# A change to a kernel

A Trainium2 kernel in raw Bass. Each change is traced through the code before it is run; then its result is given, and at the end why.

## The inputs

From the reference program:

~~~python
D_MODEL = 1024
BATCH = 1
SEQ = 256
DEPTH = 2
GRID_W = 64
CTX_LEN = 256
N_MIXERS = 3
MOD_CHUNKS = 6
NORM_EPS = 1e-6
SGU_CHUNK = 128
SGU_WIDTH = 2 * D_MODEL
SGU_GROUPS = 8
SGU_GROUP_DIM = SGU_WIDTH // SGU_GROUPS
POOL_WINDOWS = (2, 4, 8, 16)
POOL_WIDTH = D_MODEL
POOL_GROUPS = len(POOL_WINDOWS)
POOL_GROUP_DIM = POOL_WIDTH // POOL_GROUPS
HEAD_DIM = 128
N_Q_HEADS = D_MODEL // HEAD_DIM
N_KV_HEADS = 2
Q_PER_KV = N_Q_HEADS // N_KV_HEADS
AXIS_DIM = HEAD_DIM // 2
ROPE_THETA = 10000.0
ATTN_BLOCK = 128
PEER_HEADS = 8
PEER_KEYS = 128
PEER_EXPERTS = PEER_KEYS * PEER_KEYS
PEER_TOPK = 16
PEER_QDIM = 256
PEER_HALF = PEER_QDIM // 2
PEER_CHUNK = 128
kernel_name = 'hybrid_diffusion_sgu_pool_gqa_peer'
_drawn_inputs = setup_inputs
def setup_inputs(seed: int = 0) -> dict:
    key = jax.random.key(seed)
    ks = iter(jax.random.split(key, 32))
    def nrm(shape, scale):
        return jax.random.normal(next(ks), shape, jnp.float32) * scale
    d = D_MODEL
    n_sgu = len(range(0, DEPTH, N_MIXERS))
    n_pool = len(range(1, DEPTH, N_MIXERS))
    n_attn = len(range(2, DEPTH, N_MIXERS))
    qkv_w = (N_Q_HEADS + 2 * N_KV_HEADS) * HEAD_DIM
    return {
        'x': nrm((BATCH, SEQ, d), 1.0),
        'c': nrm((BATCH, d), 1.0),
        'ctx': nrm((BATCH, CTX_LEN, d), 1.0),
        'c_ctx': nrm((d,), 1.0),
        'ada_w': nrm((DEPTH, d, MOD_CHUNKS * d), 0.5 * d ** -0.5),
        'ada_b': nrm((DEPTH, MOD_CHUNKS * d), 0.02),
        'norm1_g': 1.0 + nrm((DEPTH, d), 0.05),
        'norm2_g': 1.0 + nrm((DEPTH, d), 0.05),
        'sgu_w_in': nrm((n_sgu, d, 2 * SGU_WIDTH), d ** -0.5),
        'sgu_v_gain': 1.0 + nrm((n_sgu, SGU_WIDTH), 0.05),
        'sgu_w_s': nrm((n_sgu, SGU_GROUPS, SGU_CHUNK, SGU_CHUNK), SGU_CHUNK ** -0.5),
        'sgu_b_s': 1.0 + nrm((n_sgu, SGU_GROUPS, SGU_CHUNK), 0.05),
        'sgu_w_out': nrm((n_sgu, SGU_WIDTH, d), SGU_WIDTH ** -0.5),
        'pool_w_in': nrm((n_pool, d, POOL_WIDTH), d ** -0.5),
        'pool_w_grp': nrm((n_pool, POOL_GROUPS, POOL_GROUP_DIM, POOL_GROUP_DIM), POOL_GROUP_DIM ** -0.5),
        'pool_scale': 1.0 + nrm((n_pool, POOL_WIDTH), 0.05),
        'pool_w_out': nrm((n_pool, POOL_WIDTH, d), POOL_WIDTH ** -0.5),
        'attn_w_qkv': nrm((n_attn, d, qkv_w), d ** -0.5),
        'attn_q_gain': 1.0 + nrm((n_attn, HEAD_DIM), 0.05),
        'attn_k_gain': 1.0 + nrm((n_attn, HEAD_DIM), 0.05),
        'attn_w_o': nrm((n_attn, N_Q_HEADS * HEAD_DIM, d), (N_Q_HEADS * HEAD_DIM) ** -0.5),
        'peer_w_q': nrm((DEPTH, d, PEER_HEADS * PEER_QDIM), d ** -0.5),
        'peer_k1': nrm((DEPTH, PEER_HEADS, PEER_KEYS, PEER_HALF), PEER_HALF ** -0.5),
        'peer_k2': nrm((DEPTH, PEER_HEADS, PEER_KEYS, PEER_HALF), PEER_HALF ** -0.5),
        'peer_u': nrm((DEPTH, PEER_EXPERTS, d), d ** -0.5),
        'peer_v': nrm((DEPTH, PEER_EXPERTS, d), PEER_HEADS ** -0.5),
        'final_gain': 1.0 + nrm((d,), 0.05),
    }
def setup_inputs(seed=0):
    import zlib
    import numpy as np
    out = dict(_drawn_inputs(seed))
    spreads = {}
    factors = {'norm2_g': 2.966, 'sgu_v_gain': 4.01, 'sgu_b_s': 4.168, 'pool_scale': 4.04}
    for name, (base, spread) in spreads.items():
        noise = np.random.default_rng([zlib.crc32(name.encode()), seed]).standard_normal(out[name].shape)
        drawn = base * np.exp(spread * noise) if base else spread * noise
        out[name] = __import__('jax').numpy.asarray(drawn.astype(out[name].dtype))
    for name, factor in factors.items():
        out[name] = (out[name] * factor).astype(out[name].dtype)
    return out
~~~

## The kernel

This version passes the check below. Parts that the changes do not touch are left out, as marked.

~~~python
from contextlib import ExitStack
import concourse.bass as bass
import numpy as np
from concourse import mybir
P = 128
D = 1024
KT = D // P
T = 256
TT = T // P
LAYERS = 2
CHUNKS = 6
EPS = 1e-6
SGU_W = 2048
SGU_FT = SGU_W // P
SGU_G = 8
HEADS = 8
KEYS = 128
TOPK = 16
HK = HEADS * TOPK
PG = 4
PAD = 8
EXP_TILES = KEYS
RAW = 4
BANKS = 4
HALF = 512
BAND = KEYS // 2
GRP = 8
NGRP = T // GRP
PAIRS = NGRP // 2
POOL_ORDER = [6, 7, 4, 5, 2, 3, 0, 1]
STREAM = [("w_v", 0, 16), ("w_u", 0, 16), ("w_out", 0, 16), ("w_q", 0, 16), ("u", 0, EXP_TILES), ("v", 0, EXP_TILES),
          ("p_in", 1, 8), ("p_out", 1, 8), ("w_q", 1, 16), ("u", 1, EXP_TILES), ("v", 1, EXP_TILES)]
BASE = {}
TOTAL = 0
# ... lines 35 to 37 left out
def build(nc, xt_d, c_d, ada_d, adab_d, n1_d, n2_d, fg_d, w_in_d, vg_d, ws_d, bs_d, w_out_d, p_in_d, p_grp_d,
          ps_d, p_out_d, w_q_d, k1_d, k2_d, u_d, v_d, out_d):
    fp32, f32r, bf16, u32 = mybir.dt.float32, mybir.dt.float32r, mybir.dt.bfloat16, mybir.dt.uint32
    ALU, ACT, AX = mybir.AluOpType, mybir.ActivationFunctionType, mybir.AxisListType
# ... lines 42 to 49 left out
    with ctx:
        def sb(name, shape, dt=fp32, at=None):
            return (at or ctx).enter_context(nc.sbuf_tensor(name, shape, dt))
        def sem(name):
            return ctx.enter_context(nc.semaphore(name))
        XT = sb("XT", [P, KT, T])
# ... lines 56 to 86 left out
        ps = sb("ps", [P, KT])
# ... lines 88 to 100 left out
        with ExitStack() as mix:
            UV = sb("UV", [P, 32, T], at=mix)
            gH = sb("gH", [P, SGU_FT, T], f32r, at=mix)
            gL = sb("gL", [P, SGU_FT, T], f32r, at=mix)
# ... lines 105 to 110 left out
            Z = sb("Z", [P, KT, PAD + T + PAD], at=mix)
# ... lines 112 to 128 left out
            acc_v = sb("acc_v", [P, 5, D], at=ad)
        with ExitStack() as tk:
            sb("under_topk", [P, 80 * T], at=tk)
            S = sb("S", [P, TT, 2 * HEADS, KEYS], at=tk)
# ... lines 133 to 136 left out
            C = sb("C", [P, HEADS, TOPK * TOPK], at=tk)
            M = sb("M", [P, HK // 2, TOPK], bf16, at=tk)
# ... lines 139 to 143 left out
        with ExitStack() as rr:
            R = sb("R", [P, EXP_TILES, T], at=rr)
# ... lines 146 to 148 left out
        ring = [ctx.enter_context(nc.psum_tensor(f"ring{b}", [P, 512], fp32)) for b in range(BANKS)]
        O = [ctx.enter_context(nc.psum_tensor(f"O{b}", [P, 512], fp32)) for b in range(4)]
# ... lines 151 to 162 left out
        s_modp = sem("s_modp")
# ... lines 164 to 170 left out
        s_pe = sem("s_pe")
        s_bank_a = sem("s_bank_a")
        s_bank_v = sem("s_bank_v")
# ... lines 174 to 188 left out
        s_gf = sem("s_gf")
        s_gH = sem("s_gH")
        s_gL = sem("s_gL")
        s_sc = sem("s_sc")
        s_scc = sem("s_scc")
        s_diff = sem("s_diff")
        s_exp = sem("s_exp")
        s_sel = sem("s_sel")
        s_selT = sem("s_selT")
        s_eq = sem("s_eq")
        s_one = sem("s_one")
        s_grid = sem("s_grid")
        s_gated = sem("s_gated")
        s_gH2 = sem("s_gH2")
        s_gL2 = sem("s_gL2")
        s_oc_a = sem("s_oc_a")
        s_oc_v = sem("s_oc_v")
        s_ot = sem("s_ot")
        s_pooled = sem("s_pooled")
        s_pg = sem("s_pg")
        s_late = sem("s_late")
        s_vstep = sem("s_vstep")
        s_out = sem("s_out")
        block = ctx.enter_context(nc.Block())
        def pool_bank(n):
            return O[n % 4]
        def score_bank(b, tt):
            return O[2 * (b % 2) + tt]
        def modcol(layer, chunk, j=0, n=KT):
            at = (layer * CHUNKS + chunk) * KT + j
            return mod[:, at:at + n]
        first_loads = [(csT[:, :], c_d), (adab[:, :], adab_d), (n1[:, :], n1_d)]
        small_loads = [(n2[:, :], n2_d), (fg[:, :], fg_d), (vg[:, :], vg_d), (ps[:, :], ps_d), (bs[:, :, :], bs_d),
                       (ws[:, :, :], ws_d)]
        FIRST, SMALL = 16 * len(first_loads), 16 * len(small_loads)
        NORMS = 2 * LAYERS + 1
        ADA_FRONT, ADA_U0, ADA_V0, ADA_U1 = 2 * KT, 5 * KT, 6 * KT, 11 * KT
        ADA_U = (ADA_U0, ADA_U1)
        ADA_END = 12 * KT
        ADA_SLOTS = tuple(s for s in range(12) if s % 3 < 2)
        ADA_W_V = tuple(t for t in range(16) if t % 4 < 3)
        ADA_W_OUT = (4, 5, 7, 8)
        V_LO, V_HI = BAND, 124
        W_V, W_U, W_OUT = BASE["w_v", 0], BASE["w_u", 0], BASE["w_out", 0]
        ACT_EVACS = 32
        ACT_PER_LAYER = 16 + EXP_TILES
        SEARCH = 48
        HALVES = (0, BASE["p_in", 1] - BASE["u", 0])
        BY_POOL = (BASE["u", 0], BASE["u", 1] - SEARCH)
        WHOLE = (BASE["u", 0] + SEARCH, BASE["u", 1] + SEARCH - (BASE["p_in", 1] - BASE["u", 0] - SEARCH))
        @block.sync
        def _(sp):
            def load(src, base, i, s, first=False):
                if not first:
                    sp.wait_ge(s_pe, 4 * i + (base + s - 3))
                tile = src[s] if first else src[ds(4 * i + s, 1)]
                sp.dma_start(raw[s % RAW][:, :], tile).then_inc(s_raw[s % RAW], 16)
            def load_ada(place, m):
                sp.wait_ge(s_acc, m - len(place) + 1)
                sp.dma_start(place[m % len(place)][:, :], ada_d[m]).then_inc(s_ada[m % 4], 16)
            def load_ada_v(x, k):
                sp.wait_ge(s_acc, KT * x + (ADA_V0 + k - 3))
                sp.dma_start(ada_v[k % 4][:, :], ada_d[ds(KT * x + (ADA_V0 + k), 1)]).then_inc(s_ada[k % 4], 16)
# ... lines 252 to 275 left out
            for t in range(16):
                load(stream_dram["w_out", 0], W_OUT, t // 4, t % 4)
                if t in ADA_W_OUT:
                    if t == ADA_W_OUT[0]:
                        sp.wait_ge(s_gf, SGU_FT)
                    load_ada(ada_o, m)
                    m += 1
# ... lines 283 to 314 left out
        def _(pool):
# ... lines 316 to 319 left out
            pool.iota(iota[:, :], [[1, KEYS]], base=0, channel_multiplier=0,
                      allow_small_or_imprecise_dtypes=True).then_inc(s_const, 1)
            pool.wait_ge(s_const, 5)
            pool.affine_select(out=ident[:, :], in_=ident[:, :], compare_op=ALU.not_equal, fill=1.0, base=0,
                               pattern=[[-1, P]], channel_multiplier=1).then_inc(s_const, 1)
            def low_second(layer, base, i, s):
                pool.wait_ge(s_h, 4 * i + (base + s + 1))
                nc.gpsimd.tensor_tensor(wL[s % RAW][:, HALF:], raw[s % RAW][:, HALF:], wH[s % RAW][:, HALF:].bitcast(fp32),
                                        ALU.subtract).then_inc(s_l1, 1)
            pool.wait_ge(s_acc, ADA_FRONT)
            def low_whole(base, i, s):
                pool.wait_ge(s_h, 4 * i + (base + s + 1))
                nc.gpsimd.tensor_tensor(wL[s % RAW][:, :], raw[s % RAW][:, :], wH[s % RAW][:, :].bitcast(fp32),
                                        ALU.subtract).then_inc(s_low_p, 1)
            for layer in range(LAYERS):
                base, end = (0, BASE["p_in", 1])[layer], BASE["u", layer]
# ... lines 336 to 341 left out
                if layer == 0:
                    pool.wait_ge(s_acc, ADA_U1)
                    pool.dma_start(UV[:, 0:8, :], p_grp_d).then_inc(s_late, 16)
                    pool.wait_ge(s_pe, BASE["v", 0] + 116)
                    pool.dma_start(keys[:, 0], k1_d[1]).then_inc(s_late, 16)
                    pool.dma_start(keys[:, 1], k2_d[1]).then_inc(s_late, 16)
        @block.scalar
        def _(act):
            def split_high(base, i, s):
                act.wait_ge(s_raw[s % RAW], 16 * i + (base + s) // 4 * 16 + 16)
                nc.scalar.activation(wH[s % RAW][:, :], raw[s % RAW][:, :], ACT.Copy).then_inc(s_h, 1)
            def ahead(base, i, s):
                split_high(base, i, s + 3)
            def square(j):
                return nc.scalar.activation(sq[:, j, :], XT[:, j, :], ACT.Square).then_inc(s_sq, 1)
            def root(n):
                act.wait_ge(s_ms, n + 1)
                nc.scalar.activation(std[:, :], O[0][:, 0:T], ACT.Sqrt, bias=eps[:, :]).then_inc(s_std, 1)
            def norm(n):
                root(n)
                if n == 0:
                    for s in range(3):
                        split_high(0, 0, s)
                    act.wait_ge(s_mod, 2)
                if n < NORMS - 1:
                    for k in range(KT):
                        act.wait_ge(s_xn, KT * n + k + 1)
                        nc.scalar.activation(hH[:, k, :], sq[:, k, :], ACT.Identity,
                                             bias=modcol(n // 2, 3 * (n % 2), k, 1)).then_inc(s_hH, 1)
            def gated_high(f, count):
                act.wait_ge(s_gf, count)
                nc.scalar.activation(gH[:, f, :], UV[:, SGU_FT + f, :], ACT.Copy).then_inc(s_gH, 1)
            def warm():
                nc.scalar.activation(tick[:, 6:7], eps[:, :], ACT.Gelu)
            def warm_root():
                nc.scalar.activation(tick[:, 6:7], eps[:, :], ACT.Sqrt)
# ... lines 378 to 386 left out
            for layer in range(LAYERS):
                if layer == 0:
                    warm()
                    with act.Fori(0, 16 // 4) as i:
                        for s in range(4):
                            ahead(W_V, i, s)
                            act.wait_ge(s_pe, 4 * i + (W_V + s + 1))
                            nc.scalar.activation(UV[:, ds(4 * i + (SGU_FT + s), 1), :], ring[s][:, 0:T], ACT.Gelu)\
                                .then_inc(s_bank_a, 1)
                    for t in range(16):
                        ahead(W_U, t // 4, t % 4)
                        act.wait_ge(s_pe, W_U + t + 1)
                        nc.scalar.activation(UV[:, t, :], ring[t % 4][:, 0:T], ACT.Gelu).then_inc(s_bank_a, 1)
                        if t < 8:
                            c, f = t // 4, t % 4
# ... lines 402 to 405 left out
                        if t == 8:
                            act.wait_ge(s_ssq, 1)
                            nc.scalar.activation(vstd[:, :], ssum[:, :], ACT.Sqrt, bias=eps[:, :], scale=1.0 / SGU_W)\
                                .then_inc(s_vstd, 1)
                        if t > 10:
                            for f in (2 * (t - 11), 2 * (t - 11) + 1):
                                gated_high(f, f + 1)
                    for f in range(10, SGU_FT):
                        gated_high(f, f + 1)
                    act.wait_ge(s_small, SMALL)
                    warm_root()
                    for j in range(KT):
                        for kk in range(2):
                            ahead(W_OUT, j // 2, 2 * (j % 2) + kk)
                        if j:
                            act.wait_ge(s_bank_v, 4 + j)
                            square(j - 1)
                    act.wait_ge(s_bank_v, 4 + KT)
                    square(KT - 1)
                else:
                    base = BASE["p_in", 1]
                    for j in range(KT):
                        ahead(base, j // 4, j % 4)
                    warm_root()
                    for f in range(KT):
                        gated_high(f, SGU_FT + f + 1)
                    base = BASE["p_out", 1]
                    for j in range(KT):
                        ahead(base, j // 4, j % 4)
                        if j:
                            act.wait_ge(s_bank_v, 4 + 16 + j)
                            square(j - 1)
                    act.wait_ge(s_bank_v, 4 + 16 + KT)
                    square(KT - 1)
                norm(2 * layer + 1)
                with act.Fori(0, 16 // 4) as i:
                    for s in range(4):
                        ahead(BASE["w_q", layer], i, s)
                        act.wait_ge(s_pe, 4 * i + (BASE["w_q", layer] + s + 1))
                        nc.scalar.activation(UV[:, ds(4 * i + s, 1), :], ring[s][:, 0:T], ACT.Copy)\
                            .then_inc(s_bank_a, 1)
                def experts(lo, hi):
                    with act.Fori(lo // 4, hi // 4) as i:
                        for s in range(4):
                            ahead(BASE["u", layer], i, s)
                            act.wait_ge(s_pe, 4 * i + (BASE["u", layer] + s + 1))
                            nc.scalar.activation(R[:, ds(4 * i + s, 1), :], ring[s][:, 0:T], ACT.Gelu)\
                                .then_inc(s_bank_a, 1)
# ... lines 454 to 459 left out
                def gelu(i, s):
                    row = R[:, ds(4 * i + (BAND + s), 1), :]
                    nc.scalar.activation(row, row, ACT.Gelu).then_inc(s_bank_a, 1)
                def wide_experts(lo, hi):
                    with act.Fori(lo // 4, hi // 4) as i:
                        for s in range(4):
                            if lo or s:
                                act.wait_ge(s_sum, 4 * i + (layer * BAND + s))
                            ahead(BASE["u", layer] + BAND, i, s)
                            if lo or s:
                                gelu(i, s - 1)
                            act.wait_ge(s_pe, 4 * i + (BASE["u", layer] + BAND + s + 1))
                            nc.scalar.activation(R[:, ds(4 * i + (BAND + s), 1), :], ring[s][:, T:2 * T], ACT.Copy)\
                                .then_inc(s_hl, 1)
# ... lines 474 to 479 left out
                def split_gated(i, s, first=False):
                    if not first:
                        act.wait_ge(s_pe, 4 * i + (BASE["v", layer] + s - 3))
                    nc.scalar.activation(gateH[s % 4][:, :], R[:, ds(4 * i + s, 1), :].rearrange("p a t -> p (a t)"),
                                         ACT.Copy).then_inc(s_gH2, 1)
                last = BAND // 4 - 1
                for s in range(4):
# ... lines 487 to 492 left out
                    ahead(BASE["u", layer] + BAND, last, s)
                    act.wait_ge(s_pe, BASE["u", layer] + BAND + 4 * last + s + 1)
                    nc.scalar.activation(R[:, BAND + 4 * last + s, :], ring[s][:, T:2 * T], ACT.Copy).then_inc(s_hl, 1)
                act.wait_ge(s_sum, BAND * (layer + 1))
                gelu(last, 3)
                base = BASE["v", layer]
                def ahead_gated(i, s):
                    split_gated(i, s + 3)
                    split_high(base, i, s + 3)
# ... lines 502 to 521 left out
                for tt in range(TT):
                    nc.scalar.activation(otok[:, tt, 0:512], O[2 * tt][:, :], ACT.Copy).then_inc(s_oc_a, 1)
                act.wait_ge(s_pe, base + EXP_TILES)
                nc.scalar.activation(otok[:, 1, 512:1024], O[3][:, :], ACT.Copy).then_inc(s_oc_a, 1)
                for j in range(KT):
                    act.wait_ge(s_res, KT * layer + j + 1)
# ... lines 528 to 530 left out
        def _(dve):
            steps = [0]
            def step(ins):
                steps[0] += 1
                ins.then_inc(s_vstep, 1)
                return steps[0]
            def after(n):
                dve.wait_ge(s_vstep, n)
            def low_first(base, i, s):
                dve.wait_ge(s_h, 4 * i + (base + s + 1))
                nc.vector.tensor_tensor(wL[s % RAW][:, 0:HALF], raw[s % RAW][:, 0:HALF],
                                        wH[s % RAW][:, 0:HALF].bitcast(fp32), ALU.subtract).then_inc(s_l0, 1)
            def low_tile(base, i, s):
                dve.wait_ge(s_h, 4 * i + (base + s + 1))
                nc.vector.tensor_tensor(wL[s % RAW][:, :], raw[s % RAW][:, :], wH[s % RAW][:, :].bitcast(fp32),
                                        ALU.subtract).then_inc(s_low, 1)
            def ahead(base, i, s):
                low_first(base, i, s + 2)
            def ahead_whole(base, i, s):
                low_tile(base, i, s + 2)
            def add_ada(sums, x, tile, m, k):
                a, w = sums[:, x, :], csT[:, k:k + 1]
                if k == 0:
                    nc.vector.tensor_scalar(a, tile[:, :], w, None, ALU.mult).then_inc(s_acc, 1)
                else:
                    dve.wait_ge(s_acc, m)
                    nc.vector.scalar_tensor_tensor(a, tile[:, :], w, a, ALU.mult, ALU.add).then_inc(s_acc, 1)
            def ada_front(m):
                dve.wait_ge(s_front[m], 16)
                add_ada(acc_f, m // KT, ada_f[m], m, m % KT)
            def ada_tile(place, sums, x, m):
                dve.wait_ge(s_ada[m % 4], 16 * ((m - ADA_FRONT) // 4 + 1))
                add_ada(sums, x, place[m % len(place)], m, m % KT)
            def ada_tile_v(x, k):
                dve.wait_ge(s_ada[k % 4], 32 * x + 16 * ((ADA_V0 - ADA_FRONT + k) // 4 + 1))
                a, t, w = acc_v[:, ds(x, 1), :].rearrange("p a d -> p (a d)"), ada_v[k % 4][:, :], csT[:, k:k + 1]
                if k == 0:
                    nc.vector.tensor_scalar(a, t, w, None, ALU.mult).then_inc(s_acc, 1)
                else:
                    dve.wait_ge(s_acc, KT * x + (ADA_V0 + k))
                    nc.vector.scalar_tensor_tensor(a, t, w, a, ALU.mult, ALU.add).then_inc(s_acc, 1)
            def modulations(n, chunks, bank, norms):
                lo, hi = chunks[0] * KT, (chunks[-1] + 1) * KT
                dve.wait_ge(s_modp, n)
                last = step(nc.vector.tensor_tensor(mod[:, lo:hi], bank[:, 0:hi - lo], adab[:, lo:hi], ALU.add))
                after(last)
                for m in norms:
                    gain = (n1, n2)[m % 2]
                    last = step(nc.vector.scalar_tensor_tensor(gs[:, m, :], modcol(m // 2, 3 * (m % 2) + 1), 1.0,
                                                               gain[:, m // 2 * KT:m // 2 * KT + KT], ALU.add, ALU.mult))
                after(last)
                nc.vector.memset(tick[:, 0:1], 0.0).then_inc(s_mod, 1)
            def inverse_root(n):
                dve.wait_ge(s_std, n + 1)
                after(step(nc.vector.reciprocal(rstd[:, :], std[:, :])))
            def scaled(n, k):
                nc.vector.scalar_tensor_tensor(sq[:, k, :], XT[:, k, :], gs[:, n, k:k + 1], rstd[:, :], ALU.mult,
                                               ALU.mult).then_inc(s_xn, 1)
            def low_h(n, k):
                dve.wait_ge(s_hH, KT * n + k + 1)
                nc.vector.scalar_tensor_tensor(hL[:, k, :], sq[:, k, :], modcol(n // 2, 3 * (n % 2), k, 1),
                                               hH[:, k, :].bitcast(fp32), ALU.add, ALU.subtract).then_inc(s_hin, 1)
            def norm(n):
                inverse_root(n)
# ... lines 595 to 605 left out
                for k in range(KT):
                    low_h(n, k)
                    if k + 2 < KT:
                        scaled(n, k + 2)
            def residual(layer, chunk, j, bank, half=0):
                return nc.vector.scalar_tensor_tensor(XT[:, j, :], bank[:, half * T:half * T + T],
                                                      modcol(layer, chunk, j, 1), XT[:, j, :], ALU.mult, ALU.add)
# ... lines 613 to 615 left out
            def window(x):
                return vtok[:, 1, x * T:x * T + T]
            def window_ready(g):
                place, hi_t, lo_t = window(0), window(1), window(2)
                if g == PG - 1:
                    step(nc.vector.tensor_scalar(place[:, 0:P], iota[:, :], 0.0, None, ALU.add))
                    after(step(nc.vector.tensor_scalar(place[:, P:T], iota[:, :], float(P), None, ALU.add)))
                half = float(1 << g)
                after(steps[0])
                step(nc.vector.tensor_scalar(hi_t, place, half, float(T), ALU.add, ALU.min))
                after(step(nc.vector.tensor_scalar(lo_t, place, -half, 0.0, ALU.add, ALU.max)))
                after(step(nc.vector.tensor_tensor(hi_t, hi_t, lo_t, ALU.subtract)))
                step(nc.vector.reciprocal(window(3 + g), hi_t))
            nc.vector.memset(tick[:, 1:2], 0.0).then_inc(s_bank_v, 4)
            nc.vector.memset(tick[:, 2:3], 0.0).then_inc(s_bank_a, 4)
            dve.wait_ge(s_first, FIRST)
# ... lines 632 to 648 left out
            for layer in range(LAYERS):
                if layer == 0:
# ... lines 651 to 656 left out
                    def gate_tile(f):
                        dve.wait_ge(s_mixed, f + 1)
                        g = f // (SGU_FT // SGU_G)
                        nc.vector.scalar_tensor_tensor(
                            hf[:, f % 8, :].rearrange("p (c t) -> p c t", c=TT),
                            O[f % 4][:, 0:T].rearrange("p (c t) -> p c t", c=TT), vg[:, f:f + 1],
                            bs[:, g:g + 1, :].to_broadcast([P, TT, P]), ALU.mult, ALU.add).then_inc(s_sv, 1)
                    def gate_by(f):
                        dve.wait_ge(s_sv, f + 1)
                        dve.wait_ge(s_bank_a, 4 + SGU_FT + f + 1)
                        nc.vector.tensor_tensor(UV[:, SGU_FT + f, :], hf[:, f % 8, :], UV[:, f, :], ALU.mult)\
                            .then_inc(s_gf, 1)
                    def gated_low(f):
                        dve.wait_ge(s_gH, f + 1)
                        nc.vector.tensor_tensor(gL[:, f, :], UV[:, SGU_FT + f, :], gH[:, f, :].bitcast(fp32),
                                                ALU.subtract).then_inc(s_gL, 1)
                    for t in range(16):
                        ahead(W_U, t // 4, t % 4)
# ... lines 675 to 696 left out
                        if t > 11:
                            gated_low(2 * (t - 12))
                            gated_low(2 * (t - 12) + 1)
                    for f in range(12, SGU_FT):
                        gate_tile(f)
                        gate_by(f)
                        gated_low(f - 4)
                    for f in range(12, SGU_FT):
                        gated_low(f)
                    for j in range(KT):
                        for s in range(2):
                            ahead(W_OUT, j // 2, 2 * (j % 2) + s)
                            if 2 * j + s - 1 in ADA_W_OUT:
                                ada_tile(ada_o, acc_s, 2, m)
                                m += 1
                        dve.wait_ge(s_pe, W_OUT + 4 * (j // 2) + 3 + j % 2)
                        residual(0, 2, j, ring[j % 4]).then_inc(s_bank_v, 1)
                else:
                    base = BASE["p_in", 1]
                    W = PAD + T + PAD
                    step(nc.vector.memset(Z[:, :, 0:PAD], 0.0))
                    step(nc.vector.memset(Z[:, :, PAD + T:], 0.0))
                    lev = [hf[:, :, :].rearrange("p a b -> p (a b)")[:, a * 2 * W:(a + 1) * 2 * W]
                           .rearrange("p (c w) -> p c w", c=2) for a in range(2)]
                    def pooled_full(n):
                        dve.wait_ge(s_pg, n + 1)
                        nc.vector.tensor_scalar(UV[:, SGU_FT + n, :], pool_bank(n)[:, 0:T],
                                                ps[:, POOL_ORDER[n]:POOL_ORDER[n] + 1], None, ALU.mult).then_inc(s_gf, 1)
                    def pooled_low(n):
                        dve.wait_ge(s_gH, SGU_FT + n + 1)
                        nc.vector.tensor_tensor(gL[:, n, :], UV[:, SGU_FT + n, :], gH[:, n, :].bitcast(fp32),
                                                ALU.subtract).then_inc(s_gL, 1)
                    for j in range(KT):
                        ahead(base, j // 4, j % 4)
                        f = POOL_ORDER[j]
                        g = f // 2
                        dve.wait_ge(s_pe, base + j + 1)
                        nc.vector.tensor_copy(Z[:, f, PAD:PAD + T], ring[j % 4][:, 0:T]).then_inc(s_bank_v, 1)
                        if j == 4:
                            modulations(7, (8, 9, 10), O[3], (3,))
                        if j % 2 == 0:
                            continue
                        dve.wait_ge(s_bank_v, 4 + KT + j + 1)
                        z2 = Z[:, 2 * g:2 * g + 2, :]
                        after(step(nc.vector.tensor_tensor(lev[0][:, :, 1:W - 1], z2[:, :, 0:W - 2], z2[:, :, 1:W - 1],
                                                           ALU.add)))
                        lo, hi, cur = 1, W - 1, 0
                        for m in range(1, g + 1):
                            r = 1 << (m - 1)
                            lo, hi = lo + r, hi - r
                            after(step(nc.vector.tensor_tensor(lev[1 - cur][:, :, lo:hi], lev[cur][:, :, lo - r:hi - r],
                                                               lev[cur][:, :, lo + r:hi + r], ALU.add)))
                            cur = 1 - cur
                        pooled = vtok[:, 0, 2 * g * T:(2 * g + 2) * T].rearrange("p (c t) -> p c t", c=2)
                        after(steps[0])
                        after(step(nc.vector.tensor_tensor(pooled, lev[cur][:, :, PAD:PAD + T],
                                                           window(3 + g)[:, None, :].to_broadcast([P, 2, T]), ALU.mult)))
                        nc.vector.tensor_tensor(pooled, pooled, z2[:, :, PAD:PAD + T], ALU.subtract).then_inc(s_pooled, 1)
                        if j > 4:
                            pooled_full(j - 5)
                            pooled_full(j - 4)
                        if j > 6:
                            pooled_low(0)
                            pooled_low(1)
                    for n in range(4, KT):
                        pooled_full(n)
                        pooled_low(n - 2)
                    pooled_low(KT - 2)
                    pooled_low(KT - 1)
                    base = BASE["p_out", 1]
                    for j in range(KT):
                        ahead(base, j // 4, j % 4)
                        dve.wait_ge(s_pe, base + j + 1)
                        residual(1, 2, j, ring[j % 4]).then_inc(s_bank_v, 1)
                norm(2 * layer + 1)
                def top16(values, out_v, out_i):
                    after(step(nc.vector.max(out_v[:, 0:8], values)))
                    a = step(nc.vector.max_index(out_i[:, 0:8], out_v[:, 0:8], values))
                    after(a)
                    after(step(nc.vector.match_replace(values, out_v[:, 0:8], values, -3.0e38)))
                    after(step(nc.vector.max(out_v[:, 8:16], values)))
                    return step(nc.vector.max_index(out_i[:, 8:16], out_v[:, 8:16], values))
                def fetch_scores(b):
                    for tt in range(TT):
                        dve.wait_ge(s_sc, 8 * layer + 2 * b + tt + 1)
                        nc.vector.tensor_copy(S[:, tt, 4 * b:4 * b + 4, :],
                                              score_bank(b, tt)[:, :].rearrange("p (a n) -> p a n", a=4))\
                            .then_inc(s_scc, 1)
                    dve.wait_ge(s_scc, 8 * layer + 2 * b + 2)
                def best_keys(m):
                    tt, j = m // 4 % 2, m // 8 * 4 + m % 4
                    top16(S[:, tt, j, :], top_v[:, tt, j, :], top_i[:, tt, j, :])
# ... lines 789 to 795 left out
                def topk_step(n):
# ... lines 797 to 810 left out
                    elif n == 39:
# ... lines 812 to 816 left out
                        nc.vector.tensor_tensor(ex[:, :, :, :].rearrange("p t h k -> p (t h) k"), b,
                                                b[:, :, 0:1].to_broadcast([P, TT * HEADS, TOPK]),
                                                ALU.subtract).then_inc(s_diff, 1)
                        after(steps[0])
                    elif n == 40:
# ... lines 822 to 851 left out
                def keys_of_tokens(i, x, side, n):
                    at = selK[:, side, ds(2 * GRP * i + GRP * x, GRP), :]
                    return at[:, :, None, :].to_broadcast([P, GRP, n // 2, 2])
                def pairs(row, n):
                    return row.rearrange("p (n two) -> p n two", two=2)[:, None, :, :].to_broadcast([P, GRP, n // 2, 2])
                def one_hot(i, x, band, first=False):
                    nc.vector.tensor_tensor(oneB[x][:, :, :].rearrange("p t (n two) -> p t n two", two=2),
                                            pairs(iota_b[:, :], KEYS), keys_of_tokens(i, x, 1, KEYS), ALU.is_equal)
                    if layer or band or x or not first:
                        dve.wait_ge(s_one, 2 * i + ((2 * layer + band) * NGRP + x))
                    nc.vector.tensor_tensor(oneE[:, :, :].rearrange("p t (n two) -> p t n two", two=2),
                                            pairs(iota_b[:, band * BAND:(band + 1) * BAND], BAND),
                                            keys_of_tokens(i, x, 0, BAND), ALU.is_equal).then_inc(s_eq, 1)
                def times_gates(i, x, band):
                    dve.wait_ge(s_eq, 2 * i + ((2 * layer + band) * NGRP + x + 1))
                    gates = selG[:, ds(2 * GRP * i + GRP * x, GRP), :, :]
                    nc.vector.tensor_tensor(
                        oneA[x][:, :, :, :].rearrange("p t g (n two) -> p t g n two", two=2),
                        oneE[:, :, None, :].to_broadcast([P, GRP, 3, BAND]).rearrange("p t g (n two) -> p t g n two", two=2),
                        gates[:, :, :, None, :].to_broadcast([P, GRP, 3, BAND // 2, 2]), ALU.mult).then_inc(s_one, 1)
                def multiply(i, x, band):
                    dve.wait_ge(s_grid, 2 * i + ((2 * layer + band) * NGRP + x + 1))
                    r = R[:, band * BAND:(band + 1) * BAND, ds(2 * GRP * i + GRP * x, GRP)]
                    nc.vector.tensor_tensor(r, (O, ring)[band][x][:, :].rearrange("p (t n) -> p n t", t=GRP), r,
                                            ALU.mult).then_inc(s_gated, 1)
                def gate_step(i, s, band, first=False, last=False):
                    if s == 0:
# ... lines 879 to 905 left out
                        def twice(row):
                            return row[:, :, None].to_broadcast([P, T, 2])
# ... lines 908 to 914 left out
                def low_gated(i, s):
                    dve.wait_ge(s_gH2, 4 * i + (layer * EXP_TILES + s + 1))
                    gated = ds(4 * i + s, 1)
                    nc.vector.tensor_tensor(gateL[s % 4][:, :],
                                            R[:, gated, :].rearrange("p a t -> p (a t)"),
                                            gateH[s % 4][:, :].bitcast(fp32), ALU.subtract).then_inc(s_gL2, 1)
                def whole_sum(i, s):
                    dve.wait_ge(s_hl, 4 * i + (layer * BAND + s + 1))
                    row = R[:, ds(4 * i + (BAND + s), 1), :].rearrange("p a t -> p (a t)")
                    nc.vector.tensor_tensor(row, ring[s % 4][:, 0:T], row, ALU.add).then_inc(s_sum, 1)
                for s in range(4):
                    ahead_whole(base + BAND, 0, s)
# ... lines 927 to 956 left out
                def ahead_gated(i, s):
                    low_gated(i, s + 2)
                    ahead_whole(base, i, s)
# ... lines 960 to 995 left out
                if layer == 0:
                    modulations(6, (6, 7), ring[3], (2,))
                dve.wait_ge(s_pe, base + EXP_TILES)
                nc.vector.tensor_copy(otok[:, 0, 512:1024], O[1][:, :]).then_inc(s_oc_v, 1)
                for j in range(KT):
                    if j % 2 == 0:
                        dve.wait_ge(s_ot, layer * 4 + j // 2 + 1)
                    residual(layer, 5, j, ring[j // 2], j % 2).then_inc(s_res, 1)
                norm(2 * layer + 2)
        @block.tensor
        def _(pe):
            mm = nc.tensor.matmul
            def tile_product(base, i, s, bank, xH, xL, k0=0, first=True, last=True, pairs=None, whole=None, by_pool=None):
                if whole is not None:
                    pe.wait_ge(s_low, 4 * i + (base - WHOLE[whole] + s + 1))
                if by_pool is not None:
                    pe.wait_ge(s_low_p, 4 * i + (base - BY_POOL[by_pool] + s + 1))
                for k in range(KT):
                    if whole is None and by_pool is None and k % 4 == 0:
                        pe.wait_ge((s_l0, s_l1)[k // 4], 4 * i + (base - HALVES[base >= BASE["p_in", 1]] + s + 1))
                    if pairs and k % 2 == 0:
                        pe.wait_ge(pairs[0], pairs[1] + pairs[2] * (k // 2 + 1))
                    a, b = wH[s % RAW][:, k * P:k * P + P], wL[s % RAW][:, k * P:k * P + P]
                    mm(bank[:, 0:T], a, xH[:, k0 + k, :], start=(first and k == 0), stop=False)
                    mm(bank[:, 0:T], a, xL[:, k0 + k, :], start=False, stop=False)
                    ins = mm(bank[:, 0:T], b, xH[:, k0 + k, :], start=False, stop=(last and k == KT - 1))
                ins.then_inc(s_pe, 1)
            def first_two(base, n, emptied, before):
                for t in range(2):
                    pe.wait_ge(emptied, before + t + 1)
                for k in range(KT):
                    if k % 4 == 0:
                        pe.wait_ge((s_l0, s_l1)[k // 4], base - HALVES[base >= BASE["p_in", 1]] + 2)
                    pe.wait_ge(s_hin, KT * n + k + 1)
                    for t in range(2):
                        a, b = wH[t][:, k * P:k * P + P], wL[t][:, k * P:k * P + P]
                        mm(ring[t][:, 0:T], a, hH[:, k, :], start=(k == 0), stop=False)
                        mm(ring[t][:, 0:T], a, hL[:, k, :], start=False, stop=False)
                        ins = mm(ring[t][:, 0:T], b, hH[:, k, :], start=False, stop=(k == KT - 1))
                        if k == KT - 1:
                            ins.then_inc(s_pe, 1)
            def stage(name, layer, emptied, before, lo=0, hi=None, **made):
                base = BASE[name, layer]
                tiles = {n: t for n, l, t in STREAM}[name]
                with pe.Fori(lo // 4, (tiles if hi is None else hi) // 4) as i:
                    for s in range(4):
                        pe.wait_ge(emptied, 4 * i + (before + s + 1))
                        tile_product(base, i, s, ring[s], hH, hL, **made)
            def mean(n, j):
                pe.wait_ge(s_sq, KT * n + j + 1)
                ins = mm(O[0][:, 0:T], mean_w[:, :], sq[:, j, :], start=(j == 0), stop=(j == KT - 1))
                if j == KT - 1:
                    ins.then_inc(s_ms, 1)
            def modulations(sums, lo, hi, summed, bank):
                pe.wait_ge(s_acc, summed)
                for x in range(lo, hi):
                    for j in range(KT):
                        at = KT * (x - lo) + j
                        ins = mm(bank[:, at:at + 1], sums[:, x, j * P:j * P + P], ones[:, :], start=True, stop=True)
                ins.then_inc(s_modp, 1)
            def mix_tile(f):
                if f == 0:
                    pe.wait_ge(s_vn, TT)
                if f >= 4:
                    pe.wait_ge(s_sv, f - 3)
                for c in range(TT):
                    ins = mm(O[f % 4][:, c * P:c * P + P], vtok[:, c, f * P:f * P + P],
                             ws[:, f // (SGU_FT // SGU_G), :], start=True, stop=True)
                ins.then_inc(s_mixed, 1)
            def group_product(n):
                f = POOL_ORDER[n]
                pe.wait_ge(s_pooled, n // 2 + 1)
                if n == 3:
                    pe.wait_ge(s_mod, 7)
                if n >= 4:
                    pe.wait_ge(s_gf, SGU_FT + n - 3)
                wg = UV[:, 0:8, :].rearrange("p a b -> p (a b)")
                for kk in range(2):
                    at, k = (2 * f + kk) * P, f // 2 * 2 + kk
                    ins = mm(pool_bank(n)[:, 0:T], wg[:, at:at + P], vtok[:, 0, k * T:k * T + T],
                             start=(kk == 0), stop=(kk == 1))
                ins.then_inc(s_pg, 1)
            def scores(layer, j):
                pe.wait_ge(s_bank_a, 4 + ACT_EVACS + ACT_PER_LAYER * layer + j + 1)
                b = j // 4
                if b > 1 and j % 4 == 0:
                    pe.wait_ge(s_scc, 8 * layer + 2 * (b - 1))
                for tt in range(TT):
                    ins = mm(score_bank(b, tt)[:, j % 4 * P:j % 4 * P + P], UV[:, j, tt * P:tt * P + P],
                             keys[:, j % 2, j // 2, :], start=True, stop=True)
                    if j % 4 == 3:
                        ins.then_inc(s_sc, 1)
            pe.wait_ge(s_const, 6)
            modulations(acc_f, 0, 1, KT, O[3])
            for j in range(KT):
                mean(0, j)
            modulations(acc_f, 1, 2, ADA_FRONT, O[3][:, KT:])
            for layer in range(LAYERS):
                if layer == 0:
# ... lines 1095 to 1119 left out
                        if t > 9:
                            mix_tile(2 * (t - 10))
                            mix_tile(2 * (t - 10) + 1)
                    for f in range(12, SGU_FT):
                        mix_tile(f)
                    for t in range(2 * KT):
                        i, s = t // 4, t % 4
                        j, kk = 2 * i + s % 2, s // 2
                        if kk == 0:
                            pe.wait_ge(s_bank_v, j + 1)
                        tile_product(W_OUT, i, s, ring[j % 4], gH, gL, KT * kk, first=(kk == 0), last=(kk == 1),
                                     pairs=(s_gL, KT * kk, 2) if t in (0, 2) else None)
                        if kk and i:
                            mean(1, j - 2)
                    pe.wait_ge(s_sv, SGU_FT)
                    modulations(acc_s, 2, 3, ADA_U0, O[3])
                else:
                    first_two(BASE["p_in", 1], 2, s_bank_v, KT)
                    for j in range(2, KT):
                        pe.wait_ge(s_bank_v, KT + j + 1)
                        tile_product(BASE["p_in", 1], j // 4, j % 4, ring[j % 4], hH, hL)
                        if j == 3:
                            modulations(acc_v, 2, 5, ADA_U1, O[3])
                        if j == 4:
                            pe.wait_ge(s_late, 48)
                        if j > 3 and j % 2 == 0:
                            group_product(j - 4)
                            group_product(j - 3)
                    for n in range(4, KT):
                        group_product(n)
                    for j in range(KT):
                        pe.wait_ge(s_bank_v, 2 * KT + j + 1)
                        tile_product(BASE["p_out", 1], j // 4, j % 4, ring[j % 4], gH, gL,
                                     pairs=(s_gL, SGU_FT, 2) if j == 0 else None)
                        if j > 1:
                            mean(3, j - 2)
                if layer == 0:
                    pe.wait_ge(s_keys, 32)
                n = 2 * layer + 1
                mean(n, KT - 2)
                mean(n, KT - 1)
                for t in range(17):
                    if t == 0:
                        first_two(BASE["w_q", layer], n, s_bank_a, ACT_EVACS + ACT_PER_LAYER * layer)
# ... lines 1164 to 1168 left out
                def grids(i, x, band):
                    pe.wait_ge(s_one, 2 * i + ((2 * layer + band) * NGRP + x + 1))
                    for t in range(GRP):
                        grid = (O, ring)[band][x][:, t * BAND:(t + 1) * BAND]
                        for part in range(3):
                            ins = mm(grid, oneB[x][:, t, :], oneA[x][:, t, part, :], start=(part == 0), stop=(part == 2))
                    ins.then_inc(s_grid, 1)
# ... lines 1176 to 1184 left out
                def grid_step(i, s, band, first=False, last=False):
                    if s == 0 and not first:
                        grids(i - 1, 1, band)
                    if s == (1 if last else 2):
                        grids(i, 0, band)
                    if s == 2 and last:
                        grids(i, 1, band)
                def wide_product(base, i, s, bank):
                    pe.wait_ge(s_low, 4 * i + (base - WHOLE[layer] + s + 1))
                    for k in range(KT):
                        mm(bank[:, :], wH[s][:, k * P:k * P + P], hX[:, k, :, :].rearrange("p two t -> p (two t)"),
                           start=(k == 0), stop=False)
                        ins = mm(bank[:, 0:T], wL[s][:, k * P:k * P + P], hH[:, k, :], start=False, stop=(k == KT - 1))
                    ins.then_inc(s_pe, 1)
                def banded(i, first=False, last=False):
                    for s in range(4):
                        if first:
                            pe.wait_ge(s_bank_a, before + BAND + s + 1)
                        else:
                            pe.wait_ge(s_sum, 4 * i + (layer * BAND + s - 3))
                        wide_product(BASE["u", layer] + BAND, i, s, ring[s])
                        grid_step(i, s, 0, first, last)
# ... lines 1207 to 1214 left out
                def values(i, s, first=False, last=False):
                    pe.wait_ge(s_gL2, 4 * i + (layer * EXP_TILES + s + 1))
                    pe.wait_ge(s_low, 4 * i + (base - WHOLE[layer] + s + 1))
                    for half in range(2):
# ... lines 1219 to 1227 left out
                        if last and half == 0:
                            ins.then_inc(s_half, 1)
                    ins.then_inc(s_pe, 1)
                for s in range(4):
                    values(0, s, first=(s == 0))
# ... lines 1233 to 1266 left out
def tiles_of(w, n_in):
    n = w.shape[-1]
    w = w.reshape(n_in, KT, P, n // P, P).transpose(3, 0, 2, 1, 4)
    return np.ascontiguousarray(w.reshape(n // P * n_in, P, KT * P))
def kernel(**inputs):
# ... lines 1272 to 1274 left out
    def cols(w):
        return np.ascontiguousarray(w.reshape(-1, P).T)
# ... lines 1277 to 1304 left out
    args = [nc.dram_tensor(f"in_{k}", v.shape, mybir.dt.from_np(v.dtype), kind="ExternalInput").ap()
            for k, v in arrays.items()]
    out = nc.dram_tensor("out_t", (P, KT, T), mybir.dt.float32, kind="ExternalOutput").ap()
# ... lines 1308 to 1311 left out
~~~

## The check

Each version is built for the chip and then run in the instruction-level simulator with its race detector on. The run must end, and the outputs must be finite and agree with the reference within bounds. A version can fail by a data race, a semaphore race, a deadlock, NaN or inf, wrong values, a read of memory that it has not written, or a refusal by the build. The simulator fills memory that was never written with NaN and refuses most reads of bytes that still belong to an earlier tile. The race detector takes semaphore waits and drains, with what follows from them, as order. Queue order serves between TensorE's matmuls and transposes, except in the row-tile case below; on another engine it does not order a compute instruction's write after an earlier compute instruction's read, whatever the distance. It also counts as data races, when nothing orders them, two engines on one PSUM bank and 32-partition quadrant, reads included; two matmuls from different row tiles of one tiling mode into one bank and quadrant; and two Pool instructions in which different Q7 cores both read or both write the same 16 partitions, the cores being counted from each operand's start partition. A wait on an engine's compute instruction covers its earlier compute instructions. Most reads of SBUF or PSUM bytes last written under another tensor's name are refused, padding included.

## Change 1, to the kernel above

~~~diff
--- before.py
+++ after.py
@@ -211,7 +211,7 @@
         s_out = sem("s_out")
         block = ctx.enter_context(nc.Block())
         def pool_bank(n):
-            return O[n % 4]
+            return (O[0], O[1], O[2], O[3], ring[2], ring[3], O[0], O[1])[n]
         def score_bank(b, tt):
             return O[2 * (b % 2) + tt]
         def modcol(layer, chunk, j=0, n=KT):
@@ -424,11 +424,22 @@
                     square(KT - 1)
                 else:
                     base = BASE["p_in", 1]
+                    def pooled_high(n):
+                        act.wait_ge(s_pg, n + 1)
+                        f = POOL_ORDER[n]
+                        nc.scalar.activation(gH[:, n, :], pool_bank(n)[:, 0:T], ACT.Copy, scale=ps[:, f:f + 1])\
+                            .then_inc(s_gH, 1)
                     for j in range(KT):
                         ahead(base, j // 4, j % 4)
+                        act.wait_ge(s_pe, base + j + 1)
+                        nc.scalar.activation(Z[:, POOL_ORDER[j], PAD:PAD + T], ring[j % 4][:, 0:T], ACT.Copy)\
+                            .then_inc(s_bank_v, 1)
+                        if j in (5, 7):
+                            pooled_high(j - 5)
+                            pooled_high(j - 4)
+                    for n in range(4, KT):
+                        pooled_high(n)
                     warm_root()
-                    for f in range(KT):
-                        gated_high(f, SGU_FT + f + 1)
                     base = BASE["p_out", 1]
                     for j in range(KT):
                         ahead(base, j // 4, j % 4)
@@ -718,20 +729,15 @@
                     step(nc.vector.memset(Z[:, :, PAD + T:], 0.0))
                     lev = [hf[:, :, :].rearrange("p a b -> p (a b)")[:, a * 2 * W:(a + 1) * 2 * W]
                            .rearrange("p (c w) -> p c w", c=2) for a in range(2)]
-                    def pooled_full(n):
-                        dve.wait_ge(s_pg, n + 1)
-                        nc.vector.tensor_scalar(UV[:, SGU_FT + n, :], pool_bank(n)[:, 0:T],
-                                                ps[:, POOL_ORDER[n]:POOL_ORDER[n] + 1], None, ALU.mult).then_inc(s_gf, 1)
                     def pooled_low(n):
                         dve.wait_ge(s_gH, SGU_FT + n + 1)
-                        nc.vector.tensor_tensor(gL[:, n, :], UV[:, SGU_FT + n, :], gH[:, n, :].bitcast(fp32),
-                                                ALU.subtract).then_inc(s_gL, 1)
+                        f = POOL_ORDER[n]
+                        nc.vector.scalar_tensor_tensor(gL[:, n, :], pool_bank(n)[:, 0:T], ps[:, f:f + 1],
+                                                       gH[:, n, :].bitcast(fp32), ALU.mult, ALU.subtract).then_inc(s_gL, 1)
                     for j in range(KT):
                         ahead(base, j // 4, j % 4)
                         f = POOL_ORDER[j]
                         g = f // 2
-                        dve.wait_ge(s_pe, base + j + 1)
-                        nc.vector.tensor_copy(Z[:, f, PAD:PAD + T], ring[j % 4][:, 0:T]).then_inc(s_bank_v, 1)
                         if j == 4:
                             modulations(7, (8, 9, 10), O[3], (3,))
                         if j % 2 == 0:
@@ -753,16 +759,10 @@
                                                            window(3 + g)[:, None, :].to_broadcast([P, 2, T]), ALU.mult)))
                         nc.vector.tensor_tensor(pooled, pooled, z2[:, :, PAD:PAD + T], ALU.subtract).then_inc(s_pooled, 1)
                         if j > 4:
-                            pooled_full(j - 5)
-                            pooled_full(j - 4)
-                        if j > 6:
-                            pooled_low(0)
-                            pooled_low(1)
+                            pooled_low(j - 5)
+                            pooled_low(j - 4)
                     for n in range(4, KT):
-                        pooled_full(n)
-                        pooled_low(n - 2)
-                    pooled_low(KT - 2)
-                    pooled_low(KT - 1)
+                        pooled_low(n)
                     base = BASE["p_out", 1]
                     for j in range(KT):
                         ahead(base, j // 4, j % 4)
@@ -1046,13 +1046,14 @@
                 ins = mm(O[0][:, 0:T], mean_w[:, :], sq[:, j, :], start=(j == 0), stop=(j == KT - 1))
                 if j == KT - 1:
                     ins.then_inc(s_ms, 1)
-            def modulations(sums, lo, hi, summed, bank):
+            def modulations(sums, lo, hi, summed, bank, signal=True):
                 pe.wait_ge(s_acc, summed)
                 for x in range(lo, hi):
                     for j in range(KT):
                         at = KT * (x - lo) + j
                         ins = mm(bank[:, at:at + 1], sums[:, x, j * P:j * P + P], ones[:, :], start=True, stop=True)
-                ins.then_inc(s_modp, 1)
+                if signal:
+                    ins.then_inc(s_modp, 1)
             def mix_tile(f):
                 if f == 0:
                     pe.wait_ge(s_vn, TT)
@@ -1067,8 +1068,10 @@
                 pe.wait_ge(s_pooled, n // 2 + 1)
                 if n == 3:
                     pe.wait_ge(s_mod, 7)
-                if n >= 4:
-                    pe.wait_ge(s_gf, SGU_FT + n - 3)
+                if n in (4, 5):
+                    pe.wait_ge(s_bank_v, 4 + KT + n + 3)
+                if n > 5:
+                    pe.wait_ge(s_gL, SGU_FT + n - 5)
                 wg = UV[:, 0:8, :].rearrange("p a b -> p (a b)")
                 for kk in range(2):
                     at, k = (2 * f + kk) * P, f // 2 * 2 + kk
@@ -1138,8 +1141,9 @@
                     for j in range(2, KT):
                         pe.wait_ge(s_bank_v, KT + j + 1)
                         tile_product(BASE["p_in", 1], j // 4, j % 4, ring[j % 4], hH, hL)
-                        if j == 3:
-                            modulations(acc_v, 2, 5, ADA_U1, O[3])
+                        if j < 5:
+                            x = j - 2
+                            modulations(acc_v, j, j + 1, ADA_U1, O[3][:, KT * x:], signal=(j == 4))
                         if j == 4:
                             pe.wait_ge(s_late, 48)
                         if j > 3 and j % 2 == 0:
~~~

### Trace

**Step 1. Hunks in order.**
- `pool_bank`: group outputs 0-3 stay in O[0..3]; 4 and 5 go to ring[2] and ring[3]; 6 and 7 go to O[0] and O[1].
- ACT layer 1: new `pooled_high` (PSUM to gH with scale ps, s_gH). The copies into Z move to ACT (s_bank_v). `warm_root` moves later.
- DVE layer 1: `pooled_full` is removed; `pooled_low` reads PSUM, ps and gH. The Z copy and its `s_pe` wait are removed.
- DVE order: `pooled_low(j-5)`, `pooled_low(j-4)` at j = 5 and 7, then n = 4..7.
- PE `modulations` gets `signal`.
- `group_product`: n = 4, 5 wait on s_bank_v; n = 6, 7 wait on s_gL.
- Modulation products move to j = 2, 3, 4, columns 0, 8 and 16 of O[3].

**Step 2. Counts on s_bank_v.** Initial 4, plus 8 layer-0 residuals, gives 12. ACT's eight copies bring it to 20, DVE's p_out residuals to 28. Can two engines' increments meet one wait? ACT's first copy waits `s_pe` of p_in tile 0, whose product waits s_hin, issued after DVE's layer-0 residuals. The first p_out residual waits a product that needs s_gL = 24, so all eight `pooled_low`, which follow DVE's j = 7 wait for 20. The increments are phased, so each threshold names one source.

**Step 3. Banks.**
- n = 4 waits 4+8+4+3 = 19, which is copy 6, the reader of ring[2]. n = 5 waits 20, copy 7, the reader of ring[3].
- n = 6 waits s_gL 17 (`pooled_low(0)`, O[0]); n = 7 waits 18 (O[1]). `pooled_low(n)` waits `s_gH, SGU_FT + n + 1`, so ACT's read of the bank is over as well.
- p_out product 2 rewrites ring[2]; product 0 has already waited up to s_gL 24. mean(3, 0) on O[0] comes later still. No two engines meet on a bank here.

**Step 4. Modulations.** For j = 2, 3, 4, `lo = j`, so `at` runs 0..7 in a view starting at 0, 8, 16: columns 0..23, as DVE's `bank[:, 0:hi - lo]` reads. Only j = 4 increments s_modp, keeping the count; TensorE completes matmuls in order, so the last covers the others. `acc_v` has five chunks, 40 steps from ADA_V0 = 48 to ADA_U1 = 88, the threshold waited. group_product(3) waits s_mod 7 before rewriting O[3].

**Step 5. Deadlock?** DVE j = 3 needs s_bank_v 16, copies 0..3, hence products 0..3, whose lows come from DVE j ≤ 1. DVE j = 4 waits s_modp 7, after product 4 (low made at DVE j = 2, bank freed by copy 0). PE j = 4 then runs groups 0 and 1 on s_pooled 1, made at DVE j = 1. ACT j = 5 waits s_pg 1, 2, already coming. PE j = 6 needs s_pooled 2 (DVE j = 3) and s_mod 7 (DVE j = 4). DVE j = 5 needs 18 and s_gH 17, 18 from ACT j = 5. ACT j = 7 needs s_pg 3, 4 from PE j = 6. Groups 4 to 7 need s_pooled 3, 4 and the waits of step 3. No cycle appears.

**Step 6. Operands.** `pooled_high` takes ps as a `[P, 1]` scale, which the Trainium skill allows for ACTIVATE; ACT waited `s_small, SMALL` in layer 0. `pooled_low` has one PSUM tensor and one SBUF tensor, all at partition 0. Its value is x·ps − gH, the same residue as before.

**Step 7. Removed `s_pe` wait on DVE.** `ahead` at j writes wL of tile j+2, slot of tile j−2. Is PE finished with that? It waits s_h of tile j+2, ACT's split waited s_raw, and that load waited s_pe through tile j−2. The chain holds without the removed line.

**Step 8. Early overwrites by ACT.** Z and gH lie in memory shared with layer 0's later tensors. ACT's first Z write follows s_pe of p_in tile 0, hence s_hin from DVE's norm(2), which follows DVE's layer-0 work. gH writes follow s_pg. ACT's Z columns PAD..PAD+T are disjoint from the DVE pad memsets.

**Step 9. Who orders the pad memsets before the first read?** Writers, on DVE at the start of layer 1: `step(nc.vector.memset(Z[:, :, 0:PAD], 0.0))` and the one for `PAD + T:`. They increment s_vstep but no `after` follows. First reader, at j = 1 (f = 7, g = 3): the `lev[0]` add over `z2[:, :, 0:W - 2]` and `z2[:, :, 1:W - 1]`, chunks 6 and 7, both pads included.

Before the change, `dve.wait_ge(s_bank_v, 4 + KT + j + 1)` waited on DVE's own Z copies, issued after the memsets, and so covered them. Now it waits for 14 from ACT's copies 0 and 1.

**Step 10. Is there an indirect chain?** Copy 1 waits s_pe of tile 1, from `first_two`. That needs s_l0 and s_l1 of tiles 0 and 1, s_hin and s_bank_v ≤ 10; s_l1 is Pool's, whose `low_second` waits s_h. DVE's layer-1 branch makes lows only from tile 2 on, so tiles 0 and 1 were done before the memsets; s_hin comes from norm(2), also before. ACT's splits of tiles 3 and 4 depend on loads and s_pe of tile 0 at most. DVE's low_first of tiles 2 and 3 wait only s_h. The `after` around the `lev[0]` add comes after that add is issued. No wait leads from the memsets to this read.

**Step 11. Does queue order serve?** Two DVE operations, low_first of tiles 2 and 3, stand between. The Trainium skill measures that a DVE read after write without a semaphore can be stale, and that one intervening operation removed it on silicon, but also that the compiler wants a semaphore for it. The check grants queue order only to TensorE and takes waits and drains as order. So write and read of the pads are unordered. By j = 3 the add's own `after` covers the memsets; the gap is at j = 1.

**Step 12. Weighing.** Counts, banks, operands and progress close. What remains is the pad read at j = 1, present on every schedule: a data race in SBUF on Z between DVE memset and DVE add. The values would probably be right, so the detector would be what stops it. The doubt is whether the two intervening DVE operations count as enough. The forecast is a data race.

Verdict before the run: it fails with a data race (chance of passing: 27 in 100).

### Result

The version failed with a data race.

~~~text
RaceCondition: Single-core race (core 0)
READ(Z) without proper synchronization with prior op WRITE(Z) which is DVE instruction #1256, but this READ is only synchronized with DVE instructions through #1255.
Prior Instruction I-5553 : DVE Memset out=[dt.float32@Z_set:[[2176, 128], [272, 8], [1, 8]]] mode=Const constant=0  update:S[s_vstep]++1
Current Instruction I-5560 : DVE TensorTensor wait:S[s_bank_v]>=14 out=[dt.float32@hf_set+1:[[2048, 128], [272, 2], [1, 270]]] in=[dt.float32@Z_set+1632:[[2176, 128], [272, 2], [1, 270]], dt.float32@Z_set+1633:[[2176, 128], [272, 2], [1, 270]]] op=AluOpType.add  update:S[s_vstep]++1
~~~

## Trying a fix

Step 9 found this fault. DVE #1256 (I-5553) is its `Z[:, :, 0:PAD]` memset; the reader I-5560 is the j = 1 `lev[0]` add, whose `s_bank_v` wait for 14 covers DVE only through #1255. The `PAD + T:` memset has the same gap, so one wait after both must supply the order.

~~~diff
--- before.py
+++ after.py
@@ -727,5 +727,5 @@
                     W = PAD + T + PAD
                     step(nc.vector.memset(Z[:, :, 0:PAD], 0.0))
-                    step(nc.vector.memset(Z[:, :, PAD + T:], 0.0))
+                    after(step(nc.vector.memset(Z[:, :, PAD + T:], 0.0)))
                     lev = [hf[:, :, :].rearrange("p a b -> p (a b)")[:, a * 2 * W:(a + 1) * 2 * W]
                            .rearrange("p (c w) -> p c w", c=2) for a in range(2)]
~~~

The wait on the second memset's `s_vstep` count covers the first as well, so every later DVE read of the pads is ordered. No count changes, no space is taken, and the memset needs nothing that comes after it, so no deadlock arises. The copies on ACT keep their wait for the middle columns. What remains is a second fault hidden behind the first, in the shared banks or in left-out lines; the printed waits for those close. Chance of passing: 88 in 100.

The patched version passed the check.

The pass confirms that the missing order was the fault and the check found no other one behind it; the patched version was not run on a chip. The patch cures it and keeps the whole change. DVE's `ahead` at j = 0 now waits for both memsets, which it does not need. An `after(steps[0])` just before the j = 1 `lev[0]` add would also cover them, by the printed code.

## Why change 1 failed

The check decides the case: a DVE read needs a wait or an explicit drain that covers the earlier DVE write, and queue order serves only between TensorE's matmuls and transposes. Before the change, `dve.wait_ge(s_bank_v, 4 + KT + j + 1)` counted DVE's own copies into Z, issued after the memsets. The Trainium skill calls a same-engine read after write unsafe without a semaphore, yet measured that one intervening DVE operation removed the staleness, so harm on a chip is unclear.

The trace in hindsight. Steps 9 to 11 decided it: the memsets never waited for, the threshold 14 now met by ACT, and no indirect chain. That ACT's copies meet the 14 is read from the diff.

Step 2 is false at "all eight `pooled_low`, which follow DVE's j = 7 wait for 20": `pooled_low(0)` and `pooled_low(1)` run at j = 5, after the wait for 18, so six follow. The last six still carry the phase argument.

Step 10's "tiles 0 and 1 were done before the memsets" rested on left-out lines; the message's bound at #1255 agrees. Step 12's doubt about intervening operations is settled for the checker: they do not count. Its "values would probably be right" stays a guess. The pass of the patched version agrees with the counts, banks and progress of steps 2 to 5.

To carry over. When a producer moves to another engine but keeps its semaphore, list which earlier reads and writes of the old producer's engine the old wait covered by implication, here DVE's pad memsets, and check that some remaining order still covers each before the first access that conflicts with it.
